# A change to a kernel

A Trainium2 kernel in Tile for eight cores. Each change is traced through the code before it is run; then its result is given, and at the end why.

## The inputs

From the reference program:

~~~python
D_MODEL = 1024
BATCH = 1
SEQ = 1024
DEPTH = 1
RET_HEADS = 4
RET_DK = 256
RET_DV = 512
RET_CHUNK = 128
RET_QK_W = RET_HEADS * RET_DK
RET_V_W = RET_HEADS * RET_DV
ATT_GROUPS = ((128, 1), (512, 4), (2048, 16))
N_ATT_GROUPS = len(ATT_GROUPS)
ATT_HEADS_PER_GROUP = 4
ATT_HEAD_DIM = 128
ATT_GROUP_W = ATT_HEADS_PER_GROUP * ATT_HEAD_DIM
N_ATT_HEADS = N_ATT_GROUPS * ATT_HEADS_PER_GROUP
REL_BUCKETS = 32
REL_MAX_DIST = 2048
D_FF = 4 * D_MODEL
N_BRANCHES = 2
RMS_EPS = 1e-6
GN_EPS = 1e-5
ROPE_BASE = 10000.0
IN_SIZES = ([RET_QK_W, RET_QK_W, RET_V_W, RET_V_W]
            + [ATT_GROUP_W] * (3 * N_ATT_GROUPS)
            + [D_MODEL] * N_BRANCHES)
IN_COLS = sum(IN_SIZES)
IN_OFFSETS = [sum(IN_SIZES[:i + 1]) for i in range(len(IN_SIZES) - 1)]
kernel_name = "hybrid_retention_dilated_attn_block"
_drawn_inputs = setup_float32
def setup_float32(seed: int = 0) -> dict:
    key = jax.random.key(0)
    ks = jax.random.split(key, 18)
    nrm = jax.random.normal
    f32 = jnp.float32
    return {
        "x": nrm(ks[0], (BATCH, SEQ, D_MODEL), f32),
        "c": nrm(ks[1], (BATCH, D_MODEL), f32),
        "w_ada": nrm(ks[2], (DEPTH, D_MODEL, 6 * D_MODEL), f32) * D_MODEL ** -0.5,
        "b_ada": nrm(ks[3], (DEPTH, 6 * D_MODEL), f32) * 0.02,
        "norm1_g": 1.0 + 0.02 * nrm(ks[4], (DEPTH, D_MODEL), f32),
        "w_in": nrm(ks[5], (DEPTH, D_MODEL, IN_COLS), f32) * D_MODEL ** -0.5,
        "rel_bias": nrm(ks[6], (REL_BUCKETS, N_ATT_HEADS), f32) * 0.5,
        "ret_gn_g": 1.0 + 0.02 * nrm(ks[7], (DEPTH, RET_V_W), f32),
        "ret_gn_b": 0.02 * nrm(ks[8], (DEPTH, RET_V_W), f32),
        "w_ret_out": nrm(ks[9], (DEPTH, RET_V_W, D_MODEL), f32) * RET_V_W ** -0.5,
        "w_att_out": nrm(ks[10], (DEPTH, ATT_GROUP_W, D_MODEL), f32) * ATT_GROUP_W ** -0.5,
        "w_o": nrm(ks[11], (DEPTH, D_MODEL, D_MODEL), f32) * D_MODEL ** -0.5,
        "norm2_g": 1.0 + 0.02 * nrm(ks[12], (DEPTH, D_MODEL), f32),
        "w_ff1": nrm(ks[13], (DEPTH, D_MODEL, D_FF), f32) * D_MODEL ** -0.5,
        "w_ff2": nrm(ks[14], (DEPTH, D_FF, D_MODEL), f32) * D_FF ** -0.5,
        "norm_f_g": 1.0 + 0.02 * nrm(ks[15], (D_MODEL,), f32),
    }
def setup_float32(seed=0):
    import zlib
    import numpy as np
    out = dict(_drawn_inputs(seed))
    spreads = {}
    factors = {'norm1_g': 5.291,
     'ret_gn_g': 21.418,
     'ret_gn_b': 21.525,
     'norm2_g': 13.749,
     'norm_f_g': 21.063,
     'rel_bias': 14.762}
    for name, (base, spread) in spreads.items():
        noise = np.random.default_rng([zlib.crc32(name.encode()), seed]).standard_normal(out[name].shape)
        drawn = base * np.exp(spread * noise) if base else spread * noise
        out[name] = __import__('jax').numpy.asarray(drawn.astype(out[name].dtype))
    for name, factor in factors.items():
        out[name] = (out[name] * factor).astype(out[name].dtype)
    return out
def setup_inputs():
    return {k: jnp.asarray(v).astype(jnp.bfloat16) for k, v in setup_float32(0).items()}
~~~

## The kernel

This version passes the check below. Parts that the changes do not touch are left out, as marked.

~~~python
import contextlib
import math
import numpy as np
import ml_dtypes
from concourse import mybir, bass
from concourse.libnrt import PhysicalAddress, get_dma_mask_from_physical, logical_to_physical_core_id
BF = mybir.dt.bfloat16
F32 = mybir.dt.float32
AF = mybir.ActivationFunctionType
ALU = mybir.AluOpType
AX = mybir.AxisListType
G8 = [list(range(8))]
NEG = -1e30
POOL = mybir.EngineType.Pool
MANUAL = True
def input_shard_spec():
    return {
        "w_ff1": (None, None, "hbm"),
        "w_ff2": (None, "hbm", None),
    }
def _bucket(dist):
    d = np.maximum(dist, 1).astype(np.float32)
    large = 16 + (np.log(d / np.float32(16)) / np.float32(math.log(2048 / 16)) * np.float32(16)).astype(np.int32)
    large = np.minimum(large, 31)
    return np.where(dist < 16, dist, large)
R1N, R2N = 1152, 384
def _consts():
    bf = ml_dtypes.bfloat16
    oh = np.zeros((33, R1N + 2 * R2N), np.float32)
    def fill(col, bucket_dist, valid):
        if valid:
            oh[int(_bucket(np.array([bucket_dist]))[0]), col] = 1.0
        else:
            oh[32, col] = NEG
    for y in range(R1N):
        m = 639 - y
        fill(y, m, 0 <= m <= 128)
    for y in range(R2N):
        m = 255 - y
        fill(R1N + y, m * 4, 0 <= m <= 128)
        fill(R1N + R2N + y, (m // 4) * 16, m >= 0 and m % 4 == 0 and m // 4 <= 128)
    ident = np.eye(128, dtype=np.float32)
    J = ident[::-1]
    caus = (np.arange(128)[None, :] >= np.arange(128)[:, None]).astype(np.float32)
    cst = np.concatenate([ident, J, caus, np.ones((128, 128), np.float32)], axis=1)
    rot = np.zeros((8, 128, 4, 512), np.float32)
    flag = np.zeros((8, 128, 1), np.float32)
# ... lines 48 to 50 left out
    for r in range(8):
# ... lines 52 to 57 left out
        rot[r, :, 2], rot[r, :, 3] = c * kd, s * kd
        flag[r] = math.exp(lg * 512) if p else 0.0
        hm[r] = 0.0 if p else NEG
    return oh.astype(bf), cst.astype(bf), rot.astype(bf), np.concatenate([flag, hm], axis=2)
def _target(arm, tr):
    lg = int(arm.logical)
    ph = logical_to_physical_core_id(lg - lg % 8 + tr, arm.node_id_4, trn_type="TRN2")
    return PhysicalAddress.from_phys(ph), get_dma_mask_from_physical(arm.pa.phys, ph)
def _mask0(r):
    ph = [logical_to_physical_core_id(i, 0, trn_type="TRN2") for i in (r, 0)]
    return get_dma_mask_from_physical(*ph)
def kernel(tc, ins, outs):
    nc = tc.nc
    PE, DV, AC, GP, SY = nc.tensor, nc.vector, nc.scalar, nc.gpsimd, nc.sync
    pid = nc.partition_id()
    p_ = pid % 2
    h_ = pid // 2
    x = ins["x"][0]
    w_in = ins["w_in"][0].rearrange("(k p) c -> p k c", p=128)
    w_ada = ins["w_ada"][0].rearrange("(k p) c -> p k c", p=128)
    oh_d, cst_d, rot_d, fh_d = [nc.inline_tensor(a, name=n) for a, n in zip(_consts(), ["c_oh", "c_cst", "c_rot", "c_fh"])]
    rscr = nc.dram_tensor("rscr", (1, R1N + 2 * R2N), BF)
    with contextlib.ExitStack() as es:
        P = es.enter_context(tc.sbuf_pool(name="keep", bufs=1))
        pmm = es.enter_context(tc.psum_pool(name="pmm", bufs=5))
        ph1 = contextlib.ExitStack()
        psx_cm = contextlib.ExitStack()
        psx = psx_cm.enter_context(tc.psum_pool(name="psx", bufs=1))
        sb = ph1.enter_context(tc.sbuf_pool(name="ph1", bufs=1))
        if MANUAL:
            es.enter_context(tc.manual_schedule())
        def mm():
            return pmm.tile([128, 512], F32, name="mm", tag="mm")
        def tr(n=512):
            return pmm.tile([128, n], BF, name="tr", tag="mm")
        hist = []
        def load(out, in_, depth=4):
            i = SY.dma_start(out=out, in_=in_)
            i = getattr(i, "ins", i)
            if len(hist) >= depth:
                tc.add_manual_dep(i, hist[len(hist) - depth].name, mybir.DependencyInfo(mybir.DependencyClass.Sync, mybir.DependencyReason.DATA), reason="queue depth")
            hist.append(i)
        crow = sb.tile([1, 1024], BF, name="crow")
        AC.dma_start(out=crow[:], in_=ins["c"][:, :])
        xh = sb.tile([128, 4, 1024], BF, name="xh", tag="xh")
        wad1 = sb.tile([128, 8, 256], BF, name="wad1", tag="wad1")
        for i in range(2):
            SY.dma_start(out=xh[:, 2 * i:2 * i + 2, :], in_=x[bass.ds(p_ * 512 + i * 256, 256), :].rearrange("(b p) c -> p b c", p=128))
            if i == 1:
                SY.dma_start(out=wad1[:], in_=w_ada[:, :, bass.ds(pid * 256, 256)])
        cst = P.tile([128, 512], BF, name="cst")
        vrow = sb.tile([56, 128], BF, name="vrow")
        AC.dma_start(out=cst[:], in_=cst_d[:, :])
        AC.dma_start(out=vrow[0:48, :], in_=ins["b_ada"][0].rearrange("(k p) -> k p", p=128))
        AC.dma_start(out=vrow[48:56, :], in_=ins["norm1_g"][0].rearrange("(k p) -> k p", p=128))
        ident, J, caus, ones = cst[:, 0:128], cst[:, 128:256], cst[:, 256:384], cst[:, 384:512]
        vrow2 = sb.tile([24, 128], BF, name="vrow2")
        fh = P.tile([128, 2], F32, name="fh")
        flag, hm = fh[:, 0:1], fh[:, 1:2]
        oh = sb.tile([33, R1N + 2 * R2N], BF, name="oh", tag="oh")
        rb = sb.tile([33, 3], BF, name="rb")
        DV.memset(rb[:], 1.0)
        def small_loads(n):
            if n == 0:
                SY.dma_start(out=oh[:], in_=oh_d[:, :])
                SY.dma_start(out=rb[0:32, :].unsqueeze(2), in_=ins["rel_bias"].rearrange("b (g h) -> b g h", g=3)[:, :, bass.ds(h_, 1)])
                return
            SY.dma_start(out=fh[:], in_=fh_d[bass.ds(pid, 1)].rearrange("o p a -> (o p) a"))
            for r0, ap, n in ((0, ins["norm2_g"][0], 8), (8, ins["ret_gn_g"][0, bass.ds(h_ * 512, 512)], 4),
                              (12, ins["ret_gn_b"][0, bass.ds(h_ * 512, 512)], 4), (16, ins["norm_f_g"][:], 8)):
                SY.dma_start(out=vrow2[r0:r0 + n, :], in_=ap.rearrange("(k p) -> k p", p=128))
        mhalf = P.tile([128, 2], F32, name="mhalf")
        DV.memset(mhalf[:], -0.5)
        one1 = P.tile([1, 1], BF, name="one1")
        DV.memset(one1[:], 1.0)
        wt = P.tile([128, 512], BF, name="wt")
        DV.memset(wt[:], 0.25)
        warm = P.tile([128, 1], F32, name="warm")
        AC.activation(warm[:], mhalf[:, 0:1], AF.Tanh)
        watt = P.tile([128, 8, 9, 128], BF, name="watt", tag="RA")
        wret = P.tile([128, 8, 1536], BF, name="wret", tag="RB")
        ATT0 = 6144
        order = [(1, 1), (2, 1), (0, 1), (1, 2), (2, 2), (0, 2), (0, 0), (1, 0), (2, 0)]
        slot = {gp: n for n, gp in enumerate(order)}
        def load_att(gp):
            g, part = gp
            load(watt[:, :, slot[gp], :], w_in[:, :, bass.ds(h_ * 128 + (ATT0 + (3 * g + part) * 512), 128)])
        cps = mm()
        for k in range(8):
            PE.matmul(cps[:, k:k + 1], crow[:, k * 128:(k + 1) * 128], one1[:], start=True, stop=True)
        th = sb.tile([128, 8], F32, name="th")
        AC.activation(th[:], cps[:, 0:8], AF.Tanh, scale=0.5)
        sc = P.tile([128, 8], BF, name="sc")
        DV.scalar_tensor_tensor(sc[:], th[:], 1.0, cps[:, 0:8], ALU.add, ALU.mult)
        def keep_warm(n, cols=512):
            m = psx.tile([128, 1536], F32, name="S", tag="S")
            for _ in range(n):
                PE.matmul(m[:, 0:cols], wt[:, 0:128], wt[:, 0:cols], start=True, stop=True)
        keep_warm(12)
        vc = P.tile([128, 56], F32, name="vc")
        vc2 = P.tile([128, 24], F32, name="vc2")
        def modulation_mm(w, ntile, name):
            m = mm()
            for j in range(ntile):
                for k in range(8):
                    PE.matmul(m[:, j:j + 1], w[:, k, j * 128:(j + 1) * 128], sc[:, k:k + 1], start=(k == 0), stop=(k == 7))
            mine = P.tile([128, ntile], F32, name="modmine" + name)
            def out():
                i = DV.tensor_scalar(mine[:], m[:, 0:ntile], 0.5, None, ALU.mult)
                return getattr(i, "ins", i)
            return mine, out
        def modulation_gather(mine, dst, stream):
            with tc.collective(replica_groups=G8, shared_outs=[dst], sems=1, stream=stream) as cc:
                inc = cc.remote_dma_broadcast_einops(dst, mine[:], remote_sem=cc.sems[0], repeat="R p f -> S p R f")
                cc.wait_inc(cc.sems[0], inc, acquire=[dst])
        sqt = [P.tile([128, 1024], BF, name="sq%d" % i) for i in range(2)]
        ssx = sb.tile([128, 4], F32, name="ssx")
        rsx = sb.tile([128, 4], F32, name="rsx")
        def x_sq(i):
            AC.activation(sqt[0][:], xh[:, 2 * i, :], AF.Square, scale=1.0 / 32, accum_out=ssx[:, 2 * i:2 * i + 1])
            DV.scalar_tensor_tensor(sqt[1][:], xh[:, 2 * i + 1, :], 1.0 / 1024, xh[:, 2 * i + 1, :], ALU.mult, ALU.mult, accum_out=ssx[:, 2 * i + 1:2 * i + 2])
            GP.tensor_scalar(ssx[:, 2 * i:2 * i + 2], ssx[:, 2 * i:2 * i + 2], 1e-6, None, ALU.add)
            GP.tensor_tensor(rsx[:, 2 * i:2 * i + 2], ssx[:, 2 * i:2 * i + 2], mhalf[:, 0:2], ALU.pow)
        def x_scale(b, eng):
            if eng == "v":
                DV.tensor_scalar(xh[:, b, :], xh[:, b, :], rsx[:, b:b + 1], None, ALU.mult)
            else:
                AC.mul(xh[:, b, :], xh[:, b, :], rsx[:, b:b + 1])
        mod1 = P.tile([128, 8, 2], F32, name="mod1")
        load_att(order[0])
        with tc.collective(replica_groups=G8, shared_outs=[mod1[:]], sems=1, stream="m1") as cc:
            x_sq(0)
            x_sq(1)
            x_scale(0, "v")
            x_scale(1, "a")
            mine, gate = modulation_mm(wad1, 2, "m1")
            hist += [gate()] * 4
            inc = cc.remote_dma_broadcast_einops(mod1[:], mine[:], remote_sem=cc.sems[0], repeat="R p f -> S p R f")
            cc.wait_inc(cc.sems[0], inc, acquire=[mod1[:]])
        x_scale(2, "v")
        x_scale(3, "v")
        vps = tr(56)
        PE.transpose(vps[:], vrow[:], ident[0:56, 0:56])
        DV.tensor_copy(vc[:], vps[:])
        xTs = [tr(1024), tr(1024), pmm.tile([128, 1024], BF, name="mm", tag="mm"), pmm.tile([128, 1024], BF, name="mm", tag="mm")]
        for b in range(4):
            for k in range(8):
                PE.transpose(xTs[k // 2][:, (k % 2) * 512 + b * 128:(k % 2) * 512 + (b + 1) * 128], xh[:, b, k * 128:(k + 1) * 128], ident)
        m1b = P.tile([128, 16], F32, name="m1b")
        DV.tensor_tensor(m1b[:], mod1[:].rearrange("p r f -> p (r f)"), vc[:, 0:16], ALU.add)
        A1 = P.tile([128, 8], F32, name="A1")
        DV.scalar_tensor_tensor(A1[:], m1b[:, 8:16], 1.0, vc[:, 48:56], ALU.add, ALU.mult)
        B1 = m1b
        hT = sb.tile([128, 8, 512], BF, name="hT")
        def affine(eng, out, in_, a, b):
            if eng == "v":
                DV.tensor_scalar(out, in_, a, b, ALU.mult, ALU.add)
            else:
                AC.activation(out, in_, AF.Identity, scale=a, bias=b)
        korder = (0, 2, 1, 3, 4, 6, 5, 7)
        for k in korder:
            affine("va"[(k // 2) % 2], hT[:, k, :], xTs[k // 2][:, (k % 2) * 512:(k % 2 + 1) * 512], A1[:, k:k + 1], B1[:, k:k + 1])
        for gp in order[1:5]:
            load_att(gp)
        small_loads(0)
        load_att(order[5])
        small_loads(1)
        for gp in order[6:9]:
            load_att(gp)
        xo = P.tile([128, 1024], BF, name="xo")
        for q in range(2):
            load(xo[64 * q:64 * q + 64, :], x[bass.ds(pid * 64 + 512 * q, 64), :])
        load(wret[:, :, 256:512], w_in[:, :, bass.ds(h_ * 256 + 1024, 256)])
        rot = sb.tile([128, 4, 512], BF, name="rot")
        load(rot[:], rot_d[bass.ds(pid, 1)].rearrange("o p a b -> (o p) a b"))
        rrow = sb.tile([1, R1N + 2 * R2N], BF, name="rrow", tag="rrow")
        def bias_rows():
            rps = psx.tile([128, 1536], F32, name="S", tag="S")
            for (c0, n) in ((0, 512), (512, 512), (1024, 128)):
                PE.matmul(rps[0:1, c0:c0 + n], rb[:, 0:1], oh[:, c0:c0 + n], start=True, stop=True)
            DV.tensor_copy(rrow[:, 0:1152], rps[0:1, 0:1152])
            for g in (1, 2):
                c0 = R1N + (g - 1) * R2N
                rps2 = mm()
                PE.matmul(rps2[0:1, 0:R2N], rb[:, g:g + 1], oh[:, c0:c0 + R2N], start=True, stop=True)
                AC.copy(rrow[:, c0:c0 + R2N], rps2[0:1, 0:R2N])
            SY.dma_start(out=rscr[:, :], in_=rrow[:])
        M1 = sb.tile([128, 4, 640], BF, name="M1")
        M23 = sb.tile([128, 2, 256], BF, name="M23")
        rs = rscr[:, :]
        def overlap(off, pstep, n):
            return bass.AP(tensor=rs.tensor, offset=off, ap=[[pstep, 128], [1, n]])
        def bias_tiles():
            for g in range(2):
                SY.dma_start(out=M23[:, g, :], in_=overlap(R1N + g * R2N, 1, 256))
            for r in range(4):
                SY.dma_start(out=M1[:, r, :], in_=overlap(3 - r, 4, 640))
            DV.tensor_scalar(M1[:, :, 0:128], M1[:, :, 0:128], hm, None, ALU.add)
            DV.tensor_scalar(M23[:, :, 0:128], M23[:, :, 0:128], hm, None, ALU.add)
        def proj_T(w, hh, n=512):
            m = mm()
            for k in range(8):
                PE.matmul(m[:, 0:n], w(k), hh[:, k, :], start=(k == 0), stop=(k == 7))
            return m
        evn = [0]
        def evac(out, in_, scale=None, eng=None):
            evn[0] += 1
            if eng is None:
                eng = "v" if evn[0] % 2 else "a"
            if eng == "v":
                if scale is None:
                    DV.tensor_copy(out, in_)
                else:
                    DV.tensor_scalar(out, in_, scale, None, ALU.mult)
            else:
                if scale is None:
                    AC.copy(out, in_)
                else:
                    AC.mul(out, in_, scale)
        kvsend = sb.tile([128, 2304], BF, name="kvsend")
        kvrecv = sb.tile([128, 2304], BF, name="kvrecv")
        k1own = sb.tile([128, 512], BF, name="k1own")
        v1own = sb.tile([128, 4, 128], BF, name="v1own")
        for j, (g, dst) in enumerate(((1, kvsend[:, 0:512]), (2, kvsend[:, 512:1024]), (0, k1own[:]))):
            m = mm()
            for n, k in enumerate(korder):
                PE.matmul(m[:], watt[:, k, slot[(g, 1)], :], hT[:, k, :], start=(n == 0), stop=(n == 7))
            evac(dst, m[:], eng="vav"[j])
        evac(kvsend[:, 2048:2176], k1own[:, 384:512])
        hTv = hT[:].rearrange("p k (l r) -> p k r l", r=4)
        for r in range(4):
            m = mm()
            for k in range(8):
                PE.matmul(m[:, 0:256], hTv[:, k, r, :], watt[:, k, 3:5, :].rearrange("p a b -> p (a b)"), start=(k == 0), stop=(k == 7))
            evac(kvsend[:, 1024 + r * 256:1024 + (r + 1) * 256], m[:, 0:256])
            if r == 1:
                bias_rows()
                t = tr(24)
                PE.transpose(t[:], vrow2[:], ident[0:24, 0:24])
                DV.tensor_copy(vc2[:], t[:])
        for b in (3, 0, 1, 2):
            m = mm()
            for k in range(8):
                PE.matmul(m[:, 0:128], hT[:, k, b * 128:(b + 1) * 128], watt[:, k, 5, :], start=(k == 0), stop=(k == 7))
            evac(v1own[:, b, :], m[:, 0:128])
            if b == 3:
                evac(kvsend[:, 2176:2304], v1own[:, 3, :])
        def exchange(dst, src, stream):
            with tc.collective(replica_groups=G8, shared_outs=[dst], sems=1, stream=stream) as cc:
                for arm in tc.SwitchCoreId([POOL], n=256):
                    pa, mask = _target(arm, (int(arm.logical) % 8) ^ 1)
                    cc.remote_dma(dst, src, remote_sem=cc.sems[0], pid=pa.pnc, routing_id=pa.rid, dma_engine_mask=mask)
                    cc.wait_inc(cc.sems[0], bin(mask).count("1"), acquire=[dst])
        exchange(kvrecv[:], kvsend[:], "kv")
        for n in range(2):
# ... lines 313 to 318 left out
        wad2 = sb.tile([128, 8, 512], BF, name="wad2", tag="xh")
        for n in range(2):
            load(wad2[:, :, 256 * n:256 * n + 256], w_ada[:, :, bass.ds(pid * 512 + 2048 + 256 * n, 256)])
        wg = P.tile([128, 8, 2048], BF, name="wg", tag="R1")
        for n in range(8):
            load(wg[:, :, n * 256:(n + 1) * 256], w_in[:, :, 10752 + n * 256:10752 + (n + 1) * 256])
        wao = P.tile([128, 4, 1024], BF, name="wao")
        for n in range(2):
            load(wao[:, :, 512 * n:512 * n + 512], ins["w_att_out"][0].rearrange("(k p) c -> p k c", p=128)[:, :, 512 * n:512 * n + 512])
        aq = sb.tile([128, 3, 512], BF, name="aq", tag="rrow")
        for g in range(3):
            m = proj_T(lambda k, g=g: watt[:, k, slot[(g, 0)], :], hT)
            evac(aq[:, g, :], m[:, ::-1], 128 ** -0.5)
        ysend = sb.tile([128, 8, 5, 64], BF, name="ysend")
        yrecv = P.tile([128, 8, 5, 64], BF, name="yrecv")
        ySa = ysend[:, :, 4, :].rearrange("p s (l r) -> p s l r", r=4)
        es_, dens, pTs = {}, {}, {}
        def att_scores(r):
            S = psx.tile([128, 1536], F32, name="S", tag="S")
            q = [aq[:, g, :].rearrange("p (l r) -> p r l", r=4)[:, 3 - r, :] for g in range(3)]
            def kk(buf, g):
                return buf[:, (g - 1) * 512:g * 512].rearrange("p (l r) -> p r l", r=4)[:, r, :]
            PE.matmul(S[:, 0:128], q[0], kvrecv[:, 2048:2176], start=True, stop=True)
            PE.matmul(S[:, 128:512], q[0], k1own[:, 0:384], start=True, stop=True)
# ... lines 343 to 347 left out
            nm = sb.tile([128, 2], F32, name="nm", tag="nm", bufs=2)
            DV.tensor_tensor_reduce(S[:, 0:640], S[:, 0:640], M1[:, r, :], -1.0, 3e38, ALU.add, ALU.min, nm[:, 0:1])
            DV.tensor_tensor_reduce(S[:, 640:1152], S[:, 640:1152], M23[:].rearrange("p a b -> p (a b)"), -1.0, nm[:, 0:1], ALU.add, ALU.min, nm[:, 1:2])
            e = sb.tile([128, 1152], BF, name="e", tag="e", bufs=2)
            den = sb.tile([128, 1], F32, name="den", tag="den", bufs=2)
            AC.activation(e[:], S[:, 0:1152], AF.Exp, scale=-1.0, bias=nm[:, 1:2], accum_out=den[:])
            es_[r], dens[r] = e, den
        band = ((0, 32), (0, 64), (32, 96), (64, 128), (96, 128))
        boff = (0, 32, 96, 160, 224)
        def att_norm(r):
            e, den = es_[r], dens[r]
            DV.reciprocal(den[:], den[:])
            DV.tensor_scalar(e[:], e[:], den[:], None, ALU.mult)
        def att_T(r):
            e = es_[r]
            pT = sb.tile([128, 768], BF, name="pT", tag="pT", bufs=2)
            t = tr(512)
            for c in range(4):
                PE.transpose(t[:, c * 128:(c + 1) * 128], e[:, 640 + c * 128:768 + c * 128], J)
            evac(pT[:, 0:512], t[:], eng="v")
            t = tr(256)
            for c, (l0, l1) in enumerate(band):
                PE.matmul(t[:, boff[c]:boff[c] + l1 - l0], e[:, c * 128:(c + 1) * 128], J[:, l0:l1], is_transpose=True)
            evac(pT[:, 512:768], t[:], eng="a")
            pTs[r] = pT
        def att_AV(r):
            o, pT = mm(), pTs[r]
            for c in range(4):
                b_, g = (kvrecv, kvsend)[c % 2], c // 2
                v = b_[:, 1024 + r * 256 + g * 128:1024 + r * 256 + (g + 1) * 128]
                PE.matmul(o[:, 0:128], v, pT[:, c * 128:(c + 1) * 128], start=(c == 0), stop=False)
            for c, (l0, l1) in enumerate(band):
                v = v1own[:, c - 1, :] if c else kvrecv[:, 2176:2304]
                PE.matmul(o[:, l0:l1], v, pT[:, 512 + boff[c]:512 + boff[c] + l1 - l0], start=False, stop=(c == 4))
            DV.tensor_copy(ySa[:, :, :, r], o[:, 0:128].rearrange("p (s l) -> p s l", s=8))
        def rotary_mm(w0):
            a = []
            for t in range(2):
                m = proj_T(lambda k, t=t: wret[:, k, w0 + t * 128:w0 + (t + 1) * 128], hT)
                s = sb.tile([128, 512], BF, name="rt", tag="rt", bufs=4)
                AC.copy(s[:], m[:])
                a.append(s)
            return a
        def rotary_mul(a, out, ci, o):
            c, s = rot[:, ci, :], rot[:, ci + 1, :]
            u, v, op = ((c, s, ALU.subtract), (s, c, ALU.add))[o]
            t1 = sb.tile([128, 512], BF, name="rt1", tag="rt1", bufs=2)
            t2 = sb.tile([128, 512], BF, name="rt2", tag="rt2", bufs=2)
            DV.tensor_tensor(t1[:], a[0][:], u, ALU.mult)
            DV.tensor_tensor(t2[:], a[1][:], v, ALU.mult)
            DV.tensor_tensor(out[:, o, :], t1[:], t2[:], op)
        rkT = sb.tile([128, 2, 512], BF, name="rkT")
        rqT = sb.tile([128, 2, 512], BF, name="rqT")
        rv = sb.tile([128, 4, 512], BF, name="rv")
        rkn = sb.tile([128, 4, 256], BF, name="rkn")
        stsend = sb.tile([128, 2, 512], BF, name="stsend")
        strecv = sb.tile([128, 2, 512], BF, name="strecv")
        st0 = sb.tile([128, 2, 512], BF, name="st0")
        sgg = sb.tile([128, 4, 512], BF, name="sgg", tag="oh")
        sgb = sb.tile([128, 4, 512], BF, name="sgb", tag="wad1")
        def ret_v(b):
            m = mm()
            for k in range(8):
                PE.matmul(m[:], hT[:, k, b * 128:(b + 1) * 128], wret[:, k, 512:1024], start=(k == 0), stop=(k == 7))
            evac(rv[:, b, :], m[:])
        def ret_kT():
            for b2 in range(2):
                t = tr(512)
                for b in (2 * b2, 2 * b2 + 1):
                    for d in range(2):
                        PE.transpose(t[:, (b % 2) * 256 + d * 128:(b % 2) * 256 + (d + 1) * 128], rkT[:, d, b * 128:(b + 1) * 128], ident)
                evac(rkn[:, 2 * b2:2 * b2 + 2, :].rearrange("p a b -> p (a b)"), t[:])
        def ret_state():
            for d in range(2):
                m = mm()
                for b in range(4):
                    PE.matmul(m[:], rkn[:, b, d * 128:(d + 1) * 128], rv[:, b, :], start=(b == 0), stop=(b == 3))
                evac(stsend[:, d, :], m[:])
        gt = {}
        def ret_g_tanh(t4):
            m = gm0[t4] = proj_T(lambda k: wret[:, k, 1024 + t4 * 128:1024 + (t4 + 1) * 128], hT)
            gt[t4] = sb.tile([128, 512], BF, name="tt", tag="tt", bufs=2)
            def act():
                AC.activation(gt[t4][:], m[:], AF.Tanh, scale=0.5)
            return act
        def ret_g_post(t4):
            sg = sb.tile([128, 512], BF, name="sg", tag="sg", bufs=2)
            DV.scalar_tensor_tensor(sg[:], gt[t4][:], 1.0, gm0[t4][:], ALU.add, ALU.mult)
            DV.tensor_scalar(sgg[:, t4, :], sg[:], gnh[:, t4:t4 + 1], None, ALU.mult)
            DV.tensor_scalar(sgb[:, t4, :], sg[:], gnh[:, 4 + t4:5 + t4], None, ALU.mult)
        gm0 = {}
        sT = {}
        def ret_scores(jb):
            m = mm()
            n = 512 - 128 * jb
            for d in range(2):
                PE.matmul(m[:, 0:n], rkT[:, d, jb * 128:(jb + 1) * 128], rqT[:, d, jb * 128:512], start=(d == 0), stop=(d == 1))
            s = sb.tile([128, n], BF, name="sT%d" % jb)
            DV.tensor_tensor(s[:, 0:128], m[:, 0:128], caus, ALU.mult)
            if n > 128:
                AC.copy(s[:, 128:n], m[:, 128:n])
            sT[jb] = s
        gnh = P.tile([128, 8], F32, name="gnh")
        outs_, rons = {}, {}
        def ret_out(ib):
            m = pm3.tile([128, 512], F32, name="ro", tag="ro") if ib else mm()
# ... lines 454 to 458 left out
            st = sb.tile([128, 6], F32, name="bst", tag="bst", bufs=2)
            DV.bn_stats(st[:], m[:])
            mv = sb.tile([128, 2], F32, name="mv", tag="mv", bufs=2)
            DV.bn_aggr(mv[:], st[:])
            rs_ = sb.tile([128, 4], F32, name="rs_", tag="rs_", bufs=2)
# ... lines 464 to 468 left out
        def ret_norm(ib):
            m, rs_ = outs_[ib]
            ron = sb.tile([128, 512], BF, name="ron", tag="ron", bufs=2)
            AC.activation(ron[:], m[:], AF.Identity, scale=rs_[:, 0:1], bias=rs_[:, 3:4])
            rons[ib] = ron
        def ret_fin(ib, ron):
            t = tr(512)
            for d in range(4):
                PE.transpose(t[:, d * 128:(d + 1) * 128], ron[:, d * 128:(d + 1) * 128], ident)
            cs = slice(ib * 128, (ib + 1) * 128)
            yt = sb.tile([128, 4, 128], BF, name="yt", tag="yt", bufs=2)
            DV.tensor_tensor(yt[:], t[:].rearrange("p (d i) -> p d i", d=4), sgg[:, :, cs], ALU.mult)
            DV.tensor_tensor(ysend[:, 2 * ib:2 * ib + 2, 0:4, :].rearrange("p s d i -> p d s i"), yt[:].rearrange("p d (s i) -> p d s i", s=2),
                             sgb[:, :, cs].rearrange("p d (s i) -> p d s i", s=2), ALU.add)
        DV.tensor_scalar(gnh[:], vc2[:, 8:16], 0.5, None, ALU.mult)
        sso = P.tile([128, 2], F32, name="sso")
        xon = sqt[1]
        hoT = P.tile([128, 8, 128], BF, name="hoT")
        xoT = P.tile([128, 8, 128], BF, name="xoT")
        def own_T(src, q):
            t = tr(512)
            for j in range(4):
                k = 4 * q + j
                PE.transpose(t[:, j * 128:(j + 1) * 128], src[:, k * 128:(k + 1) * 128], ident)
            return t
# ... lines 494 to 497 left out
        def own_norm():
            for q in range(2):
                t = own_T(xon, q)
                for j in range(4):
                    k = 4 * q + j
                    affine("va"[q], hoT[:, k, :], t[:, j * 128:(j + 1) * 128], A1[:, k:k + 1], B1[:, k:k + 1])
        a = rotary_mm(256)
        att_scores(0)
# ... lines 506 to 531 left out
        mod2 = P.tile([128, 8, 4], F32, name="mod2")
# ... lines 533 to 563 left out
        tg = P.tile([128, 16, 128], BF, name="tg")
        gm = {}
        def gates(q, half):
            if half == 0:
                gm[q] = mm()
            m = gm[q]
            for j in range(2 * half, 2 * half + 2):
                ct = 4 * q + j
                for k in range(8):
                    PE.matmul(m[:, j * 128:(j + 1) * 128], wg[:, k, ct * 128:(ct + 1) * 128], hoT[:, k, :], start=(k == 0), stop=(k == 7))
            if half == 1:
                AC.activation(tg[:, 4 * q:4 * q + 4, :].rearrange("p a b -> p (a b)"), m[:], AF.Tanh, scale=0.5)
        ret_norm(2)
        ret_fin(1, rons[1])
        gates(0, 0)
        ret_norm(3)
        ret_fin(2, rons[2])
        gates(0, 1)
        ret_fin(3, rons[3])
        gates(1, 0)
        with tc.collective(replica_groups=G8, shared_outs=[yrecv[:]], sems=1, stream="y") as cc:
            inc = cc.remote_dma_broadcast_einops(yrecv[:].rearrange("p r t a -> p r (t a)"), ysend[:].rearrange("p s t a -> p s (t a)"), remote_sem=cc.sems[0], rearrange="R p S f -> S p R f")
            cc.wait_inc(cc.sems[0], inc, acquire=[yrecv[:]])
        modulation_gather(mine2, mod2[:], "m2")
        gates(1, 1)
        for q in range(2):
            t = own_T(xo, q)
            evac(xoT[:, 4 * q:4 * q + 4, :].rearrange("p a b -> p (a b)"), t[:], eng="va"[q])
        for q in (2, 3):
            gates(q, 0)
            gates(q, 1)
        identf = P.tile([64, 64], F32, name="identf")
        DV.tensor_copy(identf[:], ident[0:64, 0:64])
        onesf = P.tile([64, 128], F32, name="onesf")
        DV.memset(onesf[:], 1.0)
        epsc = P.tile([128, 1], F32, name="epsc")
        DV.memset(epsc[:], 1e-6)
        AC.activation(warm[:], epsc[:], AF.Sqrt)
        m2b = P.tile([128, 32], F32, name="m2b")
        A2 = P.tile([128, 8], F32, name="A2")
        g1h = P.tile([128, 8], F32, name="g1h")
        B2, g2, gf = m2b[:, 8:16], m2b[:, 24:32], vc2[:, 16:24]
        def mod2_use():
            DV.tensor_tensor(m2b[:], mod2[:].rearrange("p r f -> p (r f)"), vc[:, 16:48], ALU.add)
            DV.tensor_scalar(g1h[:], m2b[:, 0:8], 0.5, None, ALU.mult)
            DV.scalar_tensor_tensor(A2[:], m2b[:, 16:24], 1.0, vc2[:, 0:8], ALU.add, ALU.mult)
        pm3_cm.close()
        ph1.close()
        sb = es.enter_context(tc.sbuf_pool(name="ph2", bufs=1, reuse_waits="tile"))
# ... lines 613 to 615 left out
        wro = [P.tile([128, 16, 512], BF, name="wro%d" % n, tag=t) for n, t in enumerate(("RA", "RB"))]
# ... lines 617 to 619 left out
        wo = sb.tile([128, 8, 1024], BF, name="wo")
        for n in range(4):
            load(wo[:, :, 256 * n:256 * n + 256], ins["w_o"][0].rearrange("(k p) c -> p k c", p=128)[:, :, 256 * n:256 * n + 256])
        wf1 = sb.tile([128, 8, 2048], BF, name="wf1")
        for n in range(8):
            load(wf1[:, :, n * 256:(n + 1) * 256], ins["w_ff1"][0].rearrange("(k p) c -> p k c", p=128)[:, :, n * 256:(n + 1) * 256])
        wf2 = P.tile([128, 16, 1024], BF, name="wf2", tag="R1")
# ... lines 627 to 629 left out
        def flat(t, c0, c1):
            return t[:, c0:c1, :].rearrange("p a b -> p (a b)")
        yr = yrecv[:]
        mg = sb.tile([128, 8, 128], BF, name="mg")
        W = [slice(0, 64), slice(64, 128)]
        x1T = sb.tile([128, 8, 128], F32, name="x1T")
        h2T = sb.tile([128, 8, 128], BF, name="h2T")
        y1 = sb.tile([128, 8, 128], BF, name="y1")
        u2s = {}
        def rstd(ss_ps, name):
            n = ss_ps.shape[0]
            r = sb.tile([n, 2], F32, name="rw" + name)
            AC.activation(r[:, 0:1], ss_ps, AF.Sqrt, scale=1.0 / 1024, bias=epsc[0:n, :])
            DV.reciprocal(r[:, 1:2], r[:, 0:1])
            return r[:, 1:2]
        def att_proj(w):
            m = mm()
            for ct in range(8):
                for h in range(4):
                    PE.matmul(m[:, ct * 64:(ct + 1) * 64], wao[:, h, ct * 128:(ct + 1) * 128], yr[:, 2 * h + w, 4, :], start=(h == 0), stop=(h == 3))
            u2 = sb.tile([128, 8, 64], BF, name="u2", tag="u2", bufs=2)
            DV.scalar_tensor_tensor(u2[:], tg[:, 8:16, W[w]], 1.0, m[:].rearrange("p (c a) -> p c a", c=8), ALU.add, ALU.mult)
            u2s[w] = u2
        def ret_proj(w, hook={}):
            for c4 in range(2):
                m = mm()
                for j in range(4):
                    ct = 4 * c4 + j
# ... lines 658 to 665 left out
                u1 = sb.tile([128, 4, 64], BF, name="u1", tag="u1", bufs=2)
                DV.scalar_tensor_tensor(u1[:], tg[:, cs, W[w]], 1.0, m[:, 0:256].rearrange("p (c a) -> p c a", c=4), ALU.add, ALU.mult)
                DV.tensor_tensor(mg[:, cs, W[w]], u1[:], u2s[w][:, cs, :], ALU.add)
        def w_o(w, hook={}):
            sq = sb.tile([128, 8, 64], BF, name="sqw", tag="sqw", bufs=2)
            for ct in range(8):
# ... lines 672 to 675 left out
                if ct % 2:
                    for c in (ct - 1, ct):
                        DV.scalar_tensor_tensor(x1T[:, c, W[w]], m[:, (c % 2) * 64:(c % 2 + 1) * 64], g1h[:, c:c + 1], xoT[:, c, W[w]], ALU.mult, ALU.add)
                    AC.activation(sq[:, ct - 1:ct + 1, :], x1T[:, ct - 1:ct + 1, W[w]], AF.Square)
                    if ct % 4 == 3:
                        ks = slice(ct - 3, ct + 1)
                        GP.tensor_tensor(y1[:, ks, W[w]], x1T[:, ks, W[w]], A2[:, ks].unsqueeze(2).broadcast_to([128, 4, 64]), ALU.mult)
                    if ct in hook:
                        hook[ct]()
            return sq
        def sumsq(sq, ps, cts=range(8)):
            for ct in cts:
                PE.matmul(ps, sq[:, ct, :], ones[:, 0:1], start=(ct == 0), stop=(ct == 7))
        rps = {}
        dgs = {}
        def diag(w, r):
            dgs[w] = sb.tile([64, 64], F32, name="dg%d" % w)
            DV.tensor_scalar(dgs[w][:], identf[:], r, None, ALU.mult)
        def bcast(w):
            rps[w] = pmm.tile([128, 64], F32, name="rp", tag="mm")
            PE.matmul(rps[w][:], onesf[:], dgs[w][:], start=True, stop=True)
        def h2(w):
            for n in range(2):
                ks = slice(4 * n, 4 * n + 4)
                tn = sb.tile([128, 4, 64], BF, name="tn", tag="tn", bufs=2)
                DV.tensor_tensor(tn[:], y1[:, ks, W[w]], rps[w][:].unsqueeze(1).broadcast_to([128, 4, 64]), ALU.mult)
                DV.tensor_tensor(h2T[:, ks, W[w]], tn[:], B2[:, ks].unsqueeze(2).broadcast_to([128, 4, 64]), ALU.add)
        sps = psu.tile([128, 512], F32, name="sps", tag="sps")
        uo = sb.tile([128, 16, 128], BF, name="uo")
        um = sb.tile([128, 16, 128], BF, name="um")
        def ff1(hh, u, cols, q, hook={}, per=None):
            n = cols.stop - cols.start
            per = per or 512 // n
            m = mm()
            for j in range(per):
                ct = per * q + j
# ... lines 712 to 715 left out
            rl = sb.tile([128, per, n], BF, name="rl", tag="rl", bufs=2)
            AC.activation(rl[:].rearrange("p a b -> p (a b)"), m[:, 0:per * n], AF.Relu)
            DV.tensor_tensor(u[:, per * q:per * (q + 1), cols], rl[:], rl[:], ALU.mult)
        ss = [sps[0:64, 0:1], sps[0:64, 1:2]]
# ... lines 720 to 724 left out
        def norm_a():
            sumsq(sqA, ss[0])
            diag(0, rstd(ss[0], "a"))
        ret_proj(1, {2: norm_a, 3.5: lambda: (bcast(0), h2(0))})
        sqB = []
        def norm_b():
            sumsq(sqB[0], ss[1])
            diag(1, rstd(ss[1], "b"))
        ff1(h2T, uo, W[0], 0, per=4, hook={2: lambda: sqB.append(w_o(1))})
        ff1(h2T, uo, W[0], 1, per=4, hook={6: norm_b})
        ff1(h2T, uo, W[0], 2, per=4, hook={9: lambda: (bcast(1), h2(1))})
        ff1(h2T, uo, W[0], 3, per=4)
        h2m = sb.tile([128, 8, 128], BF, name="h2m")
# ... lines 738 to 740 left out
        for q in range(4):
            ff1(h2m, um, slice(0, 128), q)
        fsend = sb.tile([128, 8, 128], BF, name="fsend")
        frecv = sb.tile([128, 8, 128], BF, name="frecv")
        for c2 in range(4):
            m = mm()
            for ks in (range(12), range(12, 16)) if c2 == 0 else (range(16),):
                for j in range(2):
                    ct = 2 * c2 + j
                    for k in ks:
                        PE.matmul(m[:, j * 128:(j + 1) * 128], wf2[:, k, ct * 128:(ct + 1) * 128], um[:, k, :], start=(k == 0 and (j == 0 or c2 > 0)), stop=(k == 15 and (j == 1 or c2 > 0)))
            for j in range(2):
                ct = 2 * c2 + j
                if c2 % 2:
                    DV.tensor_scalar(fsend[:, ct, :], m[:, j * 128:(j + 1) * 128], g2[:, ct:ct + 1], None, ALU.mult)
                else:
                    AC.mul(fsend[:, ct, :], m[:, j * 128:(j + 1) * 128], g2[:, ct:ct + 1])
        exchange(frecv[:], fsend[:], "ff")
        F = [slice(0, 80), slice(80, 128)]
        HC = [slice(0, 640), slice(640, 1024)]
        orecv = [P.tile([F[i].stop - F[i].start, 8, 1024], BF, name="orecv%d" % i, tag=t) for i, t in enumerate(("RA", "RB"))]
        prow = psu.tile([128, 512], F32, name="sps", tag="sps")
        fin_state = []
        def ff2_own(w, hook={}):
            n = F[w].stop - F[w].start
            x2 = sb.tile([128, 8, n], BF, name="x2%d" % w)
            xg = sb.tile([128, 8, n], BF, name="xg%d" % w)
            sq = sb.tile([128, 8, n], BF, name="sqf%d" % w)
            to = [pm2.tile([128, 640], BF, name="to", tag="to") for _ in range(2)]
            ps = prow[0:n, w:w + 1]
            def fin(*cts):
                sumsq(sq, ps, cts)
                for ct in cts:
                    PE.transpose(to[ct // 5][0:n, (ct % 5) * 128:(ct % 5 + 1) * 128], xg[:, ct, :], ident)
            groups = ((0, 1), (2, 3), (4, 5), (6, 7)) if w == 0 else ((0, 1), (2, 3), (4, 5), (6,), (7,))
            for c2, cts in enumerate(groups):
                m = mm()
                for j, ct in enumerate(cts):
                    for k in range(16):
                        PE.matmul(m[:, j * n:(j + 1) * n], wf2[:, k, ct * 128:(ct + 1) * 128], uo[:, k, F[w]], start=(k == 0), stop=(k == 15))
                if c2 in hook:
                    hook[c2]()
                if c2 == 0 and w == 0:
                    DV.tensor_tensor(x1T[:], frecv[:], x1T[:], ALU.add)
                for j, ct in enumerate(cts):
                    DV.scalar_tensor_tensor(x2[:, ct, :], m[:, j * n:(j + 1) * n], g2[:, ct:ct + 1], x1T[:, ct, F[w]], ALU.mult, ALU.add)
                AC.activation(sq[:, cts[0]:cts[-1] + 1, :], x2[:, cts[0]:cts[-1] + 1, :], AF.Square)
                for ct in cts:
                    DV.tensor_scalar(xg[:, ct, :], x2[:, ct, :], gf[:, ct:ct + 1], None, ALU.mult)
                if w == 1 and c2 == 2:
                    fin(0, 1, 2, 3)
                elif w == 1 and c2 > 2:
                    fin(*groups[c2 - 1])
            return to, ps, fin
        def finish(w, to, ps):
            n = F[w].stop - F[w].start
            r = rstd(ps, "f%d" % w)
            os_ = sb.tile([n, 1024], BF, name="osend%d" % w)
            DV.tensor_scalar(os_[:, 0:640], to[0][0:n, :], r, None, ALU.mult)
            AC.mul(os_[:, 640:1024], to[1][0:n, 0:384], r)
            return os_
        total = sum(bin(_mask0(r)).count("1") for r in range(1, 8))
        with tc.collective(replica_groups=G8, shared_outs=[o[:] for o in orecv], sems=4, stream="out") as cc:
            def send(w, os_):
                for arm in tc.SwitchCoreId([POOL], n=256):
                    rk = int(arm.logical) % 8
                    pa, mask = _target(arm, 0)
                    if rk:
                        for n in range(2):
                            cs = HC[n]
                            cc.remote_dma(orecv[w][:, rk, cs], os_[:, cs], remote_sem=cc.sems[2 * w + n], pid=pa.pnc, routing_id=pa.rid, dma_engine_mask=mask)
                    else:
                        if w == 0:
                            cc.wait_entry_barrier(synchronizes=[orecv[0][:], orecv[1][:]])
                        for n in range(2):
                            cc.wait_inc(cc.sems[2 * w + n], total, acquire=[orecv[w][:, 1:, HC[n]]])
            toA, psA, finA = ff2_own(0)
            osA = []
            def wave_a():
                finA(*range(8))
                osA.append(finish(0, toA, psA))
                send(0, osA[0])
            toB, psB, finB = ff2_own(1, {0: wave_a})
            finB(7)
            osB = finish(1, toB, psB)
            send(1, osB)
        od = outs[0][0].rearrange("(q r a) c -> q a r c", q=2, r=8)
        for w, os_ in enumerate((osA[0], osB)):
            with tc.If(pid == 0):
                for n in range(-1, 2):
                    cs = HC[n]
                    for q in range(2):
                        lo, hi = max(F[w].start, 64 * q), min(F[w].stop, 64 * q + 64)
                        a, b = slice(lo - 64 * q, hi - 64 * q), slice(lo - F[w].start, hi - F[w].start)
                        if lo < hi and n < 0:
                            SY.dma_start(out=od[q][a, 0, :], in_=os_[b, :])
                        elif lo < hi:
                            SY.dma_start(out=od[q][a, 1:, cs], in_=orecv[w][b, 1:, cs])
~~~

## The check

Each version is built for the chip and then run in the instruction-level simulator with its race detector on. The run must end, and the outputs must be finite and agree with the reference within bounds. A version can fail by a data race, a semaphore race, a deadlock, NaN or inf, wrong values, a read of memory that it has not written, or a refusal by the build. The simulator fills memory that was never written with NaN and refuses most reads of bytes that still belong to an earlier tile. Tile gives a tile its slot at its first write; tiles of one tag take their slots in the order in which the code first writes them, while other ready work may be reordered; a deadlock over slots is found when the kernel is built.

## Change 1, to the kernel above

~~~diff
--- before.py
+++ after.py
@@ -103,7 +103,7 @@
         wad1 = sb.tile([128, 8, 256], BF, name="wad1", tag="wad1")
         for i in range(2):
             SY.dma_start(out=xh[:, 2 * i:2 * i + 2, :], in_=x[bass.ds(p_ * 512 + i * 256, 256), :].rearrange("(b p) c -> p b c", p=128))
-            if i == 1:
+            if i == 0:
                 SY.dma_start(out=wad1[:], in_=w_ada[:, :, bass.ds(pid * 256, 256)])
         cst = P.tile([128, 512], BF, name="cst")
         vrow = sb.tile([56, 128], BF, name="vrow")
@@ -153,7 +153,7 @@
             m = psx.tile([128, 1536], F32, name="S", tag="S")
             for _ in range(n):
                 PE.matmul(m[:, 0:cols], wt[:, 0:128], wt[:, 0:cols], start=True, stop=True)
-        keep_warm(12)
+        keep_warm(10)
         vc = P.tile([128, 56], F32, name="vc")
         vc2 = P.tile([128, 24], F32, name="vc2")
         def modulation_mm(w, ntile, name):
@@ -184,39 +184,54 @@
             else:
                 AC.mul(xh[:, b, :], xh[:, b, :], rsx[:, b:b + 1])
         mod1 = P.tile([128, 8, 2], F32, name="mod1")
-        load_att(order[0])
         with tc.collective(replica_groups=G8, shared_outs=[mod1[:]], sems=1, stream="m1") as cc:
             x_sq(0)
-            x_sq(1)
-            x_scale(0, "v")
-            x_scale(1, "a")
             mine, gate = modulation_mm(wad1, 2, "m1")
             hist += [gate()] * 4
             inc = cc.remote_dma_broadcast_einops(mod1[:], mine[:], remote_sem=cc.sems[0], repeat="R p f -> S p R f")
+            x_scale(0, "v")
+            x_scale(1, "v")
+            x_sq(1)
             cc.wait_inc(cc.sems[0], inc, acquire=[mod1[:]])
-        x_scale(2, "v")
-        x_scale(3, "v")
+        load_att(order[0])
         vps = tr(56)
         PE.transpose(vps[:], vrow[:], ident[0:56, 0:56])
-        DV.tensor_copy(vc[:], vps[:])
-        xTs = [tr(1024), tr(1024), pmm.tile([128, 1024], BF, name="mm", tag="mm"), pmm.tile([128, 1024], BF, name="mm", tag="mm")]
-        for b in range(4):
-            for k in range(8):
-                PE.transpose(xTs[k // 2][:, (k % 2) * 512 + b * 128:(k % 2) * 512 + (b + 1) * 128], xh[:, b, k * 128:(k + 1) * 128], ident)
+        AC.copy(vc[:], vps[:])
+        hT = sb.tile([128, 8, 512], BF, name="hT")
         m1b = P.tile([128, 16], F32, name="m1b")
-        DV.tensor_tensor(m1b[:], mod1[:].rearrange("p r f -> p (r f)"), vc[:, 0:16], ALU.add)
         A1 = P.tile([128, 8], F32, name="A1")
-        DV.scalar_tensor_tensor(A1[:], m1b[:, 8:16], 1.0, vc[:, 48:56], ALU.add, ALU.mult)
         B1 = m1b
-        hT = sb.tile([128, 8, 512], BF, name="hT")
         def affine(eng, out, in_, a, b):
             if eng == "v":
                 DV.tensor_scalar(out, in_, a, b, ALU.mult, ALU.add)
             else:
                 AC.activation(out, in_, AF.Identity, scale=a, bias=b)
-        korder = (0, 2, 1, 3, 4, 6, 5, 7)
-        for k in korder:
-            affine("va"[(k // 2) % 2], hT[:, k, :], xTs[k // 2][:, (k % 2) * 512:(k % 2 + 1) * 512], A1[:, k:k + 1], B1[:, k:k + 1])
+        korder = (0, 4, 1, 5, 2, 6, 3, 7)
+        def x_T(i):
+            ts = [tr(1024), tr(1024)]
+            for b in range(2):
+                for k in korder:
+                    PE.transpose(ts[k // 4][:, (k % 4) * 256 + b * 128:(k % 4) * 256 + (b + 1) * 128], xh[:, 2 * i + b, k * 128:(k + 1) * 128], ident)
+            return ts
+        def x_affine(i, ts):
+            for k in korder:
+                affine("va"[k // 4], hT[:, k, i * 256:(i + 1) * 256], ts[k // 4][:, (k % 4) * 256:(k % 4 + 1) * 256], A1[:, k:k + 1], B1[:, k:k + 1])
+        def k_half(g, i, m):
+            for n, k in enumerate(korder):
+                PE.matmul(m[:, i * 256:(i + 1) * 256], watt[:, k, slot[(g, 1)], :], hT[:, k, i * 256:(i + 1) * 256], start=(n == 0), stop=(n == 7))
+        ts0 = x_T(0)
+        keep_warm(4)
+        DV.tensor_tensor(m1b[:], mod1[:].rearrange("p r f -> p (r f)"), vc[:, 0:16], ALU.add)
+        DV.scalar_tensor_tensor(A1[:], m1b[:, 8:16], 1.0, vc[:, 48:56], ALU.add, ALU.mult)
+        x_affine(0, ts0)
+        mk = [mm()]
+        k_half(1, 0, mk[0])
+        x_scale(2, "v")
+        x_scale(3, "v")
+        ts1 = x_T(1)
+        x_affine(1, ts1)
+        mk.append(mm())
+        k_half(2, 0, mk[1])
         for gp in order[1:5]:
             load_att(gp)
         small_loads(0)
@@ -279,10 +294,13 @@
         k1own = sb.tile([128, 512], BF, name="k1own")
         v1own = sb.tile([128, 4, 128], BF, name="v1own")
         for j, (g, dst) in enumerate(((1, kvsend[:, 0:512]), (2, kvsend[:, 512:1024]), (0, k1own[:]))):
-            m = mm()
-            for n, k in enumerate(korder):
-                PE.matmul(m[:], watt[:, k, slot[(g, 1)], :], hT[:, k, :], start=(n == 0), stop=(n == 7))
-            evac(dst, m[:], eng="vav"[j])
+            if j < 2:
+                k_half(g, 1, mk[j])
+            else:
+                mk.append(mm())
+                for n, k in enumerate(korder):
+                    PE.matmul(mk[2][:], watt[:, k, slot[(g, 1)], :], hT[:, k, :], start=(n == 0), stop=(n == 7))
+            evac(dst, mk[j][:], eng="vav"[j])
         evac(kvsend[:, 2048:2176], k1own[:, 384:512])
         hTv = hT[:].rearrange("p k (l r) -> p k r l", r=4)
         for r in range(4):
@@ -579,8 +597,8 @@
         ret_norm(3)
         ret_fin(2, rons[2])
         gates(0, 1)
+        gates(1, 0)
         ret_fin(3, rons[3])
-        gates(1, 0)
         with tc.collective(replica_groups=G8, shared_outs=[yrecv[:]], sems=1, stream="y") as cc:
             inc = cc.remote_dma_broadcast_einops(yrecv[:].rearrange("p r t a -> p r (t a)"), ysend[:].rearrange("p s t a -> p s (t a)"), remote_sem=cc.sems[0], rearrange="R p S f -> S p R f")
             cc.wait_inc(cc.sems[0], inc, acquire=[yrecv[:]])
@@ -757,7 +775,7 @@
                     AC.mul(fsend[:, ct, :], m[:, j * 128:(j + 1) * 128], g2[:, ct:ct + 1])
         exchange(frecv[:], fsend[:], "ff")
         F = [slice(0, 80), slice(80, 128)]
-        HC = [slice(0, 640), slice(640, 1024)]
+        HC = [slice(640, 1024), slice(0, 320), slice(320, 640)]
         orecv = [P.tile([F[i].stop - F[i].start, 8, 1024], BF, name="orecv%d" % i, tag=t) for i, t in enumerate(("RA", "RB"))]
         prow = psu.tile([128, 512], F32, name="sps", tag="sps")
         fin_state = []
@@ -800,20 +818,19 @@
             AC.mul(os_[:, 640:1024], to[1][0:n, 0:384], r)
             return os_
         total = sum(bin(_mask0(r)).count("1") for r in range(1, 8))
-        with tc.collective(replica_groups=G8, shared_outs=[o[:] for o in orecv], sems=4, stream="out") as cc:
+        with tc.collective(replica_groups=G8, shared_outs=[o[:] for o in orecv], sems=6, stream="out") as cc:
             def send(w, os_):
                 for arm in tc.SwitchCoreId([POOL], n=256):
                     rk = int(arm.logical) % 8
                     pa, mask = _target(arm, 0)
                     if rk:
-                        for n in range(2):
-                            cs = HC[n]
-                            cc.remote_dma(orecv[w][:, rk, cs], os_[:, cs], remote_sem=cc.sems[2 * w + n], pid=pa.pnc, routing_id=pa.rid, dma_engine_mask=mask)
+                        for n, cs in enumerate(HC):
+                            cc.remote_dma(orecv[w][:, rk, cs], os_[:, cs], remote_sem=cc.sems[3 * w + n], pid=pa.pnc, routing_id=pa.rid, dma_engine_mask=mask)
                     else:
                         if w == 0:
                             cc.wait_entry_barrier(synchronizes=[orecv[0][:], orecv[1][:]])
-                        for n in range(2):
-                            cc.wait_inc(cc.sems[2 * w + n], total, acquire=[orecv[w][:, 1:, HC[n]]])
+                        for n in range(3):
+                            cc.wait_inc(cc.sems[3 * w + n], total, acquire=[orecv[w][:, 1:, HC[n]]])
             toA, psA, finA = ff2_own(0)
             osA = []
             def wave_a():
@@ -827,7 +844,7 @@
         od = outs[0][0].rearrange("(q r a) c -> q a r c", q=2, r=8)
         for w, os_ in enumerate((osA[0], osB)):
             with tc.If(pid == 0):
-                for n in range(-1, 2):
+                for n in range(-1, 3):
                     cs = HC[n]
                     for q in range(2):
                         lo, hi = max(F[w].start, 64 * q), min(F[w].stop, 64 * q + 64)
~~~

### Trace

1. Hunks, in order.
   - `wad1` load is issued after the first `xh` half instead of the second (SY queue).
   - `keep_warm(12)` becomes `keep_warm(10)` (psx tag S).
   - The m1 collective body is reordered, `load_att(order[0])` moves below it, and `vc` is copied by ScalarE. Transposes are split by token half (`ts0`, `ts1`, tag mm, one bank each). `korder` changes. `k_half` writes half banks of `mk[0]` and `mk[1]`; `keep_warm(4)` stands after `x_T(0)`, ahead of both.
   - The K projection loop finishes `mk[0]` and `mk[1]` by the second half, and `mk[2]` whole.
   - `gates(1, 0)` moves ahead of `ret_fin(3, ...)`.
   - `HC` has three slices; the out collective has six semaphores; the store loop becomes `range(-1, 3)`.

2. `wad1` and `keep_warm`. The load still precedes `modulation_mm(wad1, 2, "m1")` in the code, and `wad1` is the first tile of its tag. The warm matmuls write S from `wt`, which `DV.memset(wt[:], 0.25)` fills. Only counts and order alter here.

3. The m1 collective: does any scale run before its `rsx`? `x_sq(0)` writes `rsx[:, 0:2]`, then `x_scale(0)` and `x_scale(1)` read columns 0 and 1. `x_sq(1)` squares `xh` blocks 2 and 3, and writes columns 2 and 3 before `x_scale(2, "v")` and `x_scale(3, "v")`. The in-place writes of blocks 0 and 1 follow the squares that read them. The GpSimd operations of `x_sq(1)` now sit between the send and `cc.wait_inc`; their operands come only from local work (`xh` loads, ScalarE, VectorE), and this core's send of the collective stands ahead of them. Closed.

4. `hist`. Before: one load, then four gates. Now the four gates come first, so `load_att(order[0])` has `len(hist) == 4` and depends on `hist[0]`, the gate `tensor_scalar`. That gate needs `wad1`, whose load is earlier on SY, and no later SY load. No cycle follows.

5. Transposes, first half. `x_T(0)` takes two banks: `ts[k // 4]`, columns `(k % 4) * 256 + b * 128`. For k=0, b=0 columns 0:128; k=5, b=1 columns 384:512; k=7, b=1 columns 896:1024. 1024 bf16 are 2048 bytes, one bank. `x_affine(0, ts0)` reads `ts[0]` on VectorE and `ts[1]` on ScalarE, so the two engines sit in different banks. It writes `hT[:, k, 0:256]`, all eight k. `A1` and `B1` are written just above, from `mod1` after its wait and from `vc`, which is the complete 56-column copy. Closed.

6. Slots of tag mm, five of them. `cps` 0, modulation 1, `vps` 2, `ts0` 3 and 4, `mk[0]` 0, `ts1` 1 and 2, `mk[1]` 3 after `x_affine(0)` has read `ts0[0]`, `mk[2]` 4. Each reused slot's readers stand earlier in the code, and none waits on a later tile. No deadlock over slots.

7. Half-bank groups. Does `start=True` of the second half destroy the first? The group on columns 0:256 runs n=0..7 and ends before the group on 256:512 starts. The Trainium skill's PSUM page states that `first_mm` clears the bits over the whole bank, not the data, so a finished group keeps its sums. `evac` reads 512 columns after both halves. Closed.

8. Who writes the weights that `k_half` reads? It reads `watt[:, k, slot[(g, 1)], :]`. `order = [(1, 1), (2, 1), (0, 1), ...]`, so `slot[(1, 1)]` is 0 and `slot[(2, 1)]` is 1.
   - `k_half(1, 0, mk[0])` reads slot 0, and `load_att(order[0])` above it fills `watt[:, :, 0, :]`. This one is ordered.
   - `k_half(2, 0, mk[1])` reads slot 1. The loader of slot 1 is `load_att(order[1])`, and that is the first trip of `for gp in order[1:5]: load_att(gp)`, which stands directly below `k_half(2, 0, mk[1])`. Is there another writer of slot 1 above? `load_att` is the only printed function that writes `watt`, and the only call before is for `order[0]`. `watt` is the first tile of tag RA in the keep pool; `wro` and `orecv` use that tag much later.
   So eight matmuls (k in 0, 4, 1, 5, 2, 6, 3, 7) take as stationary operand 128 columns per partition that nothing has written. Tile derives dependencies from code order: the later load is a write after this read, so it is made to wait for the matmuls rather than supply them. No schedule can put the data there first.

9. What follows from step 8: the bytes hold the simulator's NaN fill, and the first half of `mk[1]` would carry it to `kvsend[:, 512:1024]`. The read itself comes first. The second half, `k_half(2, 1, mk[1])` in the later loop, runs after the loads and is sound, as is `mk[2]` with slot 2.

10. `gates(1, 0)` before `ret_fin(3, ...)`. `gates(1, 0)` opens `gm[1]` and holds one mm slot; `ret_fin(3)` takes one more with `tr(512)` and frees it after VectorE reads it. `wg` and `hoT` are not altered. Closed on the printed lines; `ret_out` is partly left out.

11. The out collective. `HC` is 640:1024, 0:320, 320:640, which covers 1024 columns once. Semaphore `3 * w + n` runs 0..5 with `sems=6`. Each one receives `total` from the seven senders and one wait names it. `os_` is written on 0:640 by VectorE and on 640:1024 by ScalarE before `send`. In the store loop n=-1 takes `HC[-1]`, but that pass uses only `od[q][a, 0, :]`, so `cs` is unused; n=0..2 stores each received slice. Closed.

12. Ranking. The only fault found is step 8: weights of slot 1 read before their load exists, certain on every schedule and every core, early in the run. The forecast is a read of memory never written; NaN in the values would be its consequence, so a report under NaN is the nearest alternative.

Verdict before the run: it reads memory that it has not written, or goes out of bounds (chance of passing: 3 in 100).

### Result

The version read memory that it had not written, or went out of bounds.

~~~text
concourse.bass_interp.WorkerFailure: Worker process crashed during simulation: 1 (exit code 1), 2 (exit code 1), 3 (exit code 1), 4 (exit code 1), 5 (exit code 1), 6 (exit code 1), 8 (exit code 1)
Worker 1 raised RuntimeError: Attempt to read data for sbuf tensor watt_140 (id: 19) accessed memory that's uninitialized
(The other workers' errors are in this exception's `raised`, and on stderr.)
~~~

## Trying a fix

Step 8 found this fault: the message's `watt_140` is the `watt` tile, whose slot 1 `k_half(2, 0, mk[1])` reads before `load_att(order[1])`. The load must precede that read; placing it beside `load_att(order[0])` keeps the split projection. The printed slot 0 and slot 2 reads are sound.

~~~diff
--- before.py
+++ after.py
@@ -195,4 +195,5 @@
             cc.wait_inc(cc.sems[0], inc, acquire=[mod1[:]])
         load_att(order[0])
+        load_att(order[1])
         vps = tr(56)
         PE.transpose(vps[:], vrow[:], ident[0:56, 0:56])
@@ -233,5 +234,5 @@
         mk.append(mm())
         k_half(2, 0, mk[1])
-        for gp in order[1:5]:
+        for gp in order[2:5]:
             load_att(gp)
         small_loads(0)
~~~

Slot 1 is now written above its first reader, so the matmuls wait for the load. The loop starts at `order[2]`, so each of the nine slots is still loaded once. The moved load depends on `hist[1]`, a gate that needs no later load, and no tile or space is added. The remaining risk is a second fault later in the run, for example in the six-semaphore collective, that the early crash hid. Chance of passing: 90 in 100.

The patched version passed the check.

The run confirms that the early load of slot 1 supplies the first group 2 matmuls and that the early crash hid no second fault that this check reports; the patched version was not run on a chip. The patch cures the fault and gives up no part of the change. No other SY load stands between the old and new places, so the load could equally stand just above `k_half(2, 0, mk[1])`. No run tested the other hunks alone.

## Why change 1 failed

The rule comes from the code and the message: the bytes that a plain matmul takes as weights must be written before it reads them, and Tile takes its dependencies from code order, so a load below the read cannot supply it. Before the change, the loop of loads stood above the K projections, the first readers of slot 1. A chip would be harmed too: it would multiply by whatever SBUF held, giving wrong K values for 256 tokens of group 2 (not run).

The trace in hindsight. The forecast was right, and step 8 decided it. The patched version keeps the other hunks and passes, so for the simulator the result settles the doubts of steps 3 to 7, 10 and 11 together: the reordered m1 body, `hist`, the mm slots, the half-bank groups, `gates(1, 0)` and the six semaphores. Step 10 rested partly on left-out lines of `ret_out`. The NaN of step 9 was a consequence, and the read was refused before it. Step 12's "every core" rests on the printed code, which has no branch by core there; the message lists workers 1 to 6 and 8, and prints the error text of worker 1 alone.

To carry over. When a change hoists a read, such as part of a matmul, above a loop of loads, check for every slice it reads that a write of that very slice already stands above it, since a load of a neighbouring slice of the same tile does not cover it.
